# A change to a kernel

A Trainium2 kernel in Tile. Each change is traced through the code before it is run; then its result is given, and at the end why.

## The inputs

From the reference program:

~~~python
D_MODEL = 1024
BATCH = 1
SEQ = 256
DEPTH = 2
D_FF = 2816
MLA_HEADS = 8
Q_LORA = 256
KV_LORA = 128
QK_NOPE = 64
QK_ROPE = 32
V_HEAD = 64
QK_HEAD = QK_NOPE + QK_ROPE
MLA_WIDTH = MLA_HEADS * V_HEAD
ROPE_THETA = 10000.0
Q_BLOCK = 128
POOL_WINDOWS = (2, 4, 8, 16)
POOL_GROUPS = len(POOL_WINDOWS)
POOL_WIDTH = D_MODEL - MLA_WIDTH
POOL_GROUP_DIM = POOL_WIDTH // POOL_GROUPS
EVEN_IN = Q_LORA + KV_LORA + QK_ROPE + POOL_WIDTH
CHUNK = 128
SG_GROUPS = 4
SG_WIDTH = D_MODEL
SG_GROUP_DIM = SG_WIDTH // SG_GROUPS
EPS = 1e-6
N_EVEN = (DEPTH + 1) // 2
N_ODD = DEPTH // 2
MAX_POS_OFFSET = 4096
kernel_name = "hybrid_mla_pool_gmlp_macaron"
_drawn_inputs = setup_inputs
def setup_inputs(seed: int = 0) -> dict:
    key = jax.random.key(seed)
    ks = jax.random.split(key, 24)
    f32 = jnp.float32
    def nrm(k, shape, fan_in):
        return jax.random.normal(k, shape, f32) * (fan_in ** -0.5)
    def gain(k, shape):
        return 1.0 + 0.02 * jax.random.normal(k, shape, f32)
    x = jax.random.normal(ks[0], (BATCH, SEQ, D_MODEL), f32)
    offset = jax.random.randint(ks[1], (BATCH, 1), 0, MAX_POS_OFFSET, dtype=jnp.int32)
    positions = (offset + jnp.arange(SEQ, dtype=jnp.int32)[None, :]).astype(jnp.int32)
    return {
        "x": x,
        "positions": positions,
        "ffn_norm": gain(ks[2], (DEPTH, 2, D_MODEL)),
        "ffn_w_gate": nrm(ks[3], (DEPTH, 2, D_MODEL, D_FF), D_MODEL),
        "ffn_w_up": nrm(ks[4], (DEPTH, 2, D_MODEL, D_FF), D_MODEL),
        "ffn_w_down": nrm(ks[5], (DEPTH, 2, D_FF, D_MODEL), D_FF),
        "mix_norm": gain(ks[6], (DEPTH, D_MODEL)),
        "even_w_in": nrm(ks[7], (N_EVEN, D_MODEL, EVEN_IN), D_MODEL),
        "q_a_norm": gain(ks[8], (N_EVEN, Q_LORA)),
        "kv_a_norm": gain(ks[9], (N_EVEN, KV_LORA)),
        "w_uq": nrm(ks[10], (N_EVEN, Q_LORA, MLA_HEADS * QK_HEAD), Q_LORA),
        "w_ukv": nrm(ks[11], (N_EVEN, KV_LORA, MLA_HEADS * (QK_NOPE + V_HEAD)), KV_LORA),
        "q_norm": gain(ks[12], (N_EVEN, QK_HEAD)),
        "k_norm": gain(ks[13], (N_EVEN, QK_HEAD)),
        "pool_w": nrm(ks[14], (N_EVEN, POOL_GROUPS, POOL_GROUP_DIM, POOL_GROUP_DIM), POOL_GROUP_DIM),
        "pool_scale": gain(ks[15], (N_EVEN, POOL_WIDTH)),
        "even_w_out": nrm(ks[16], (N_EVEN, D_MODEL, D_MODEL), D_MODEL),
        "odd_w_in": nrm(ks[17], (N_ODD, D_MODEL, 2 * SG_WIDTH), D_MODEL),
        "sg_norm": gain(ks[18], (N_ODD, SG_WIDTH)),
        "sg_w": nrm(ks[19], (N_ODD, SG_GROUPS, CHUNK, CHUNK), CHUNK),
        "sg_b": gain(ks[20], (N_ODD, SG_GROUPS, CHUNK)),
        "odd_w_out": nrm(ks[21], (N_ODD, SG_WIDTH, D_MODEL), SG_WIDTH),
    }
def setup_inputs(seed=0):
    import zlib
    import numpy as np
    out = dict(_drawn_inputs(seed))
    spreads = {}
    factors = {'ffn_norm': 3.743,
     'mix_norm': 3.137,
     'q_a_norm': 8.0,
     'kv_a_norm': 8.0,
     'q_norm': 8.0,
     'k_norm': 8.0,
     'pool_scale': 13.556,
     'sg_norm': 44.095,
     'sg_b': 31.201}
    for name, (base, spread) in spreads.items():
        noise = np.random.default_rng([zlib.crc32(name.encode()), seed]).standard_normal(out[name].shape)
        drawn = base * np.exp(spread * noise) if base else spread * noise
        out[name] = __import__('jax').numpy.asarray(drawn.astype(out[name].dtype))
    for name, factor in factors.items():
        out[name] = (out[name] * factor).astype(out[name].dtype)
    return out
~~~

## The kernel

This version passes the check below. Parts that the changes do not touch are left out, as marked.

~~~python
from contextlib import ExitStack
import numpy as np
import concourse.bass as bass
import concourse.tile as tile
from concourse import mybir
from concourse._compat import with_exitstack
F32 = mybir.dt.float32
F32R = mybir.dt.float32r
I32 = mybir.dt.int32
AF = mybir.ActivationFunctionType
ALU = mybir.AluOpType
AX = mybir.AxisListType
P = 128
T = 256
TB = T // P
D = 1024
KD = D // P
FF = 2816
FB = 256
NB = FF // FB
H = 8
NOPE = 64
ROPE = 32
RH = ROPE // 2
QK = NOPE + ROPE
VH = 64
LAT = 416
QL = 256
KVL = 128
NG = 4
WINDOWS = (2, 4, 8, 16)
PAD = 16
CHUNK = 1024
EPS = 1e-6
NEG = -1e30
MAGIC = 12582912.0
WARM = 20
POOL_SPLITS = (9, 13, 15, 17, 18)
SPLIT = 4096.0
INV_2PI = 0.15915494309189535
PI_SAFE = 3.1415925
PAR = {}
_n = 0
for _name, _w in (("ffn", 4 * KD), ("mix", 2 * KD), ("qa", 2), ("kva", 1), ("pscale", NG),
                  ("sgn", KD), ("gq", 1), ("gk", 1)):
    PAR[_name] = _n
    _n += _w
NPAR = _n
CST = {}
_n = 0
for _name, _w in (("ident", P), ("mask", 2 * P), ("tril", P), ("invf", RH), ("invw", NG),
                  ("invc", NG * PAD)):
    CST[_name] = _n
    _n += _w
NCST = _n
def two_pi_parts():
    parts, rest = [], 2.0 * np.pi
    for _ in range(3):
        m, e = np.frexp(rest)
        part = np.ldexp(np.round(m * 2.0**12) / 2.0**12, e)
        parts.append(float(part))
        rest -= part
    parts.append(float(np.float32(rest)))
    return parts
@with_exitstack
def trunk_kernel(
    ctx: ExitStack,
    tc: tile.TileContext,
    par_x0: bass.AP,
    xT: bass.AP,
    pos: bass.AP,
    row: bass.AP,
    cst: bass.AP,
    w_gu: bass.AP,
    w_down: bass.AP,
    ew_lat: bass.AP,
    ew_p: bass.AP,
    w_uq: bass.AP,
    w_ukv: bass.AP,
    pool_w: bass.AP,
    ew_out: bass.AP,
    ow_v: bass.AP,
    ow_u: bass.AP,
    sg_w: bass.AP,
    ow_out: bass.AP,
    outT: bass.AP,
):
    nc = tc.nc
    PSUM = bass.MemoryType.PSUM
    const = ctx.enter_context(tc.tile_pool(name="const", bufs=1))
    wpool = ctx.enter_context(tc.tile_pool(name="weights", bufs=1))
    xpool = ctx.enter_context(tc.tile_pool(name="acts", bufs=1))
    spool = ctx.enter_context(tc.tile_pool(name="small", bufs=2))
    psum = ctx.enter_context(tc.tile_pool(name="psum", bufs=4, space=PSUM))
    ctx.enter_context(tc.manual_schedule())
    uid = [0]
    def nm(s):
        uid[0] += 1
        return f"{s}_{uid[0]}"
    def acc_bank():
        return psum.tile([P, 512], F32, tag="acc", name=nm("acc"))
    def rot_bank():
        return psum.tile([P, 512], F32, tag="rot", name=nm("rot"))
    def small(shape, tag, bufs=2):
        return spool.tile(shape, F32, tag=tag, name=nm(tag), bufs=bufs)
    def ffn_chunks(li):
        gu = [[w_gu[li, b, c] for c in range(4)] for b in range(NB)]
        dn = [w_down[li, b, :, :, h * 512 : (h + 1) * 512].rearrange("j p n -> p j n")
              for h in range(2) for b in range(NB)]
        return sum(gu, []) + dn
    even_in = [ew_lat[c] for c in range(4)] + [ew_p[0, 0], ew_p[0, 1], w_ukv, w_uq[0], w_uq[1],
                                               ew_p[1, 0], ew_p[1, 1]]
    even_out = [ew_out[k] for k in (7, 6, 5, 4, 0, 1, 2, 3)]
    odd_in = [ow_v[k] for k in range(KD)] + [ow_u[c, kh] for c in range(4) for kh in range(2)]
    odd_out = [ow_out[2 * j : 2 * j + 2, :, h * 512 : (h + 1) * 512].rearrange("k p n -> p k n")
               for h in range(2) for j in range(KD // 2)]
    chunks = (ffn_chunks(0) + even_in + even_out + ffn_chunks(1)
              + ffn_chunks(2) + odd_in + odd_out + ffn_chunks(3))
    shared = {len(ffn_chunks(0)) + i for i in POOL_SPLITS}
    RAW = 5
    PAIRS = 6
    LOOK = 3
    HEAD = 4
    st = {"dma": 0, "hi": 0, "split": 0, "use": 0}
    raws, pairs, open_ = {}, {}, {}
    def emit_dma():
        i = st["dma"]
        st["dma"] += 1
        n = int(np.prod(chunks[i].shape[1:]))
        r = wpool.tile([P, CHUNK], F32, tag="raw", name=f"raw_{i}", bufs=RAW)
        raws[i] = (r, n)
        if i >= HEAD:
            dst = r[:, :n]
            if len(chunks[i].shape) == 3:
                dst = dst.rearrange("p (k n) -> p k n", k=chunks[i].shape[1])
            nc.sync.dma_start(dst, chunks[i])
    def emit_hi():
        i = st["hi"]
        st["hi"] += 1
        r, n = raws.pop(i)
        hi = wpool.tile([P, CHUNK], F32R, tag="whi", name=f"whi_{i}", bufs=PAIRS)
        lo = wpool.tile([P, CHUNK], F32R, tag="wlo", name=f"wlo_{i}", bufs=PAIRS)
        pairs[i] = (hi, lo)
        open_[i] = (r, hi, lo, n)
        if i >= HEAD:
            nc.scalar.copy(hi[:, :n], r[:, :n])
    def emit_split():
        i = st["split"]
        st["split"] += 1
        r, hi, lo, n = open_.pop(i)
        if i >= HEAD:
            eng = nc.gpsimd if i in shared else nc.vector
            eng.tensor_sub(lo[:, :n], r[:, :n], hi[:, :n].bitcast(F32))
        return r, hi, lo
    def split(r, hi, lo, cs, eng):
        nc.scalar.copy(hi[:, cs], r[:, cs])
        eng.tensor_sub(lo[:, cs], r[:, cs], hi[:, cs].bitcast(F32))
    def advance(to_split, cap=None):
        def loads():
            while st["dma"] < min(st["split"] + RAW, len(chunks)):
                emit_dma()
        while st["split"] < min(to_split, len(chunks)):
            loads()
            while st["hi"] < min(max(st["split"] + 2, HEAD), cap or len(chunks), len(chunks)):
                emit_hi()
            emit_split()
        loads()
    def next_chunk(k, look=LOOK, cap=None):
        i = st["use"]
        st["use"] += 1
        advance(i + 1 + look, cap)
        hi, lo = pairs.pop(i)
        n = int(np.prod(chunks[i].shape[1:]))
        return tuple(t[:, :n].rearrange("p (k n) -> p k n", k=k) for t in (hi, lo))
    def next_chunks(n, k):
        cap = st["use"] + PAIRS
        return [next_chunk(k, min(LOOK, PAIRS - 1 - i), cap) for i in range(n)]
    def mm3(out, wh, wl, xh, xl, start, stop):
        nc.tensor.matmul(out, wl, xh, start=start, stop=False, skip_group_check=True)
        nc.tensor.matmul(out, wh, xl, start=False, stop=False, skip_group_check=True)
        nc.tensor.matmul(out, wh, xh, start=False, stop=stop, skip_group_check=True)
    def mm2(bank, wh, wl, x, start, stop):
        nc.tensor.matmul(bank[:, 0:T], wl, x[:, 1, :], start=start, stop=False, skip_group_check=True)
        nc.tensor.matmul(bank, wh, x.rearrange("p s t -> p (s t)"), start=False, stop=stop,
                         skip_group_check=True)
    par_h = const.tile([P, NPAR + KD * T], F32, name="par_h")
    par_sb = par_h[:, 0:NPAR]
    hT = par_h[:, NPAR:].rearrange("p (k t) -> p k t", k=KD)
    cst_sb = const.tile([P, NCST], F32, name="cst_sb")
    def pcol(name, i, n=1):
        o = PAR[name] + i
        return par_sb[:, o : o + n]
    def cview(name, n):
        return cst_sb[:, CST[name] : CST[name] + n]
    ident = cview("ident", P)
    ones = const.tile([P, P], F32, name="ones")
    nc.gpsimd.memset(ones, 1.0)
    ones_r = const.tile([P, P], F32R, name="ones_r")
    nc.gpsimd.tensor_copy(ones_r, ones)
    cmean = const.tile([P, 3], F32, name="cmean")
    for i, n in enumerate((D, QL, KVL)):
        nc.gpsimd.memset(cmean[:, i : i + 1], 1.0 / n)
    mhalf = const.tile([P, 16], F32, name="mhalf")
    nc.gpsimd.memset(mhalf, -0.5)
    warm = const.tile([P, 2], F32, name="warm")
    nc.gpsimd.tensor_tensor(warm[:, 1:2], ones[:, 0:1], mhalf[:, 0:1], op=ALU.pow)
    def preload(func):
        nc.scalar.activation(warm[:, 0:1], ones[:, 0:1], func)
    def rsqrt(out, x, n):
        nc.gpsimd.tensor_tensor(out, x, mhalf[:, :n], op=ALU.pow)
    class Norm:
        pass
    def norm_begin(gname, goff):
        s = Norm()
        s.gname, s.goff = gname, goff
        s.x = xpool.tile([P, KD, 2, T], F32R, tag="x", name=nm("x"), bufs=2)
        s.xl, s.xh = s.x[:, :, 0, :], s.x[:, :, 1, :]
        s.sum = None
        return s
    def norm_hi(s, k):
        nc.scalar.activation(s.xh[:, k, :], hT[:, k, :], AF.Copy, scale=pcol(s.gname, s.goff + k))
    def norm_lo(s, k):
        nc.vector.scalar_tensor_tensor(s.xl[:, k, :], hT[:, k, :], pcol(s.gname, s.goff + k),
                                       s.xh[:, k, :].bitcast(F32), op0=ALU.mult, op1=ALU.subtract)
    def norm_sq(s, k, eng=nc.gpsimd):
        sq = small([P, T], "sq", bufs=3)
        nc.scalar.activation(sq, hT[:, k, :], AF.Square)
        if s.sum is None:
            s.sum = sq
        else:
            t = small([P, T], "sqsum", bufs=3)
            eng.tensor_add(t, s.sum, sq)
            s.sum = t
    def norm_sum(s, bank):
# ... lines 235 to 242 left out
        rh = spool.tile([P, TB], F32R, tag="r_hi", name=nm("r_hi"), bufs=2)
# ... lines 244 to 246 left out
        s.dg = spool.tile([P, 2, T], F32R, tag="diag", name=nm("diag"), bufs=1)
# ... lines 248 to 251 left out
    def norm_row(s, half=False, bank=None):
        bc = (s.bank if bank is None else bank)[:, T : 2 * T]
        for tb in range(TB):
            ts = slice(tb * P, (tb + 1) * P)
# ... lines 256 to 265 left out
    def bank3(b):
        return b.rearrange("p (m t) -> p m t", m=2)
    def residual(accs, m):
        nc.vector.tensor_add(hT[:, m, :], bank3(accs[m // 2])[:, m % 2, :], hT[:, m, :])
    def add_halves(out, tmp, banks):
        for i, bank in enumerate(banks):
            nc.scalar.copy(tmp[:, i, :], bank[:, 0:T])
        for i, bank in enumerate(banks):
            nc.vector.tensor_add(out[:, i, :], bank[:, T:], tmp[:, i, :])
    def add_bank(bank, m):
        for half in (bank[:, T:], bank[:, 0:T]):
            nc.vector.tensor_add(hT[:, m, :], half, hT[:, m, :])
    def finisher(add, nxt):
        def step(m):
            if m < KD:
                add(m)
                norm_hi(nxt, m)
            if m > 0:
                norm_lo(nxt, m - 1)
                norm_sq(nxt, m - 1)
        return step
    def finish(add, nxt):
        step = finisher(add, nxt)
        for m in range(KD + 1):
            step(m)
    def out_tile(accs, m, w, a, first, last):
        ms = slice(m * P, (m + 1) * P)
        mm3(bank3(accs[m // 2])[:, m % 2, :], w[0][:, 0, ms], w[1][:, 0, ms], a[0], a[1],
            start=first and m % 2 == 0, stop=last)
    def ffn(s, nxt_args, sets, first=False):
        with tc.tile_pool(name=nm("ffn"), bufs=2) as fp:
            def gate_up(b, hooks={}):
                banks = [sets[b % 2]() for _ in range(4)]
                kk = 2
                for c in range(KD // kk):
                    if c in hooks:
                        hooks[c]()
                    wh, wl = next_chunk(kk)
                    for kc in range(kk):
                        k = c * kk + kc
                        for i, bank in enumerate(banks):
                            ms = slice(i * P, (i + 1) * P)
                            mm2(bank, wh[:, kc, ms], wl[:, kc, ms], s.x[:, k], k == 0, k == KD - 1)
                return banks
            def evacuate(banks):
                gu = fp.tile([P, 4, T], F32, tag="gu", name=nm("gu"))
                a = fp.tile([P, 4, T], F32, tag="a", name=nm("a"), bufs=1)
                add_halves(gu, a, banks)
                return gu
            pp = fp.tile([P, 2 * NB, 2, T], F32R, tag="pp", name=nm("pp"), bufs=1)
            def epilogue(b, gu):
                bc = lambda r: r.unsqueeze(1).to_broadcast([P, 2, T])
                t, p = gu[:, 0:2, :], gu[:, 2:4, :]
                nc.vector.tensor_mul(t, t, bc(s.rb))
                nc.scalar.activation(t, t, AF.Silu)
                nc.vector.tensor_mul(p, p, bc(s.rbh))
                nc.vector.tensor_mul(p, p, t)
                out = pp[:, 2 * b : 2 * b + 2]
                nc.scalar.copy(out[:, :, 1, :], p)
                nc.vector.tensor_sub(out[:, :, 0, :], p, out[:, :, 1, :].bitcast(F32))
            held = {}
            def late(b):
                epilogue(b, held.pop(b))
            def mid():
                norm_row(s, half=True, bank=sets[1]() if first else None)
                late(0)
            def squares(ks):
                for k in ks:
                    norm_sq(s, k, nc.vector)
            if first:
# ... lines 336 to 338 left out
                for b in range(3, NB):
                    hooks[b] = {1: lambda b=b: late(b - 2)}
            else:
                hooks = {1: {0: lambda: norm_sum(s, sets[0]()), 2: mid}}
            for b in range(NB):
                held[b] = evacuate(gate_up(b, hooks.get(b, {})))
                if b > 0 and not first:
                    late(b)
                if first and b == 3:
                    early_loads()
            nxt = norm_begin(*nxt_args) if nxt_args else None
            K = 2 * NB
            banks = {}
            def down(k, m, w, last=K - 1):
                ms = slice((m % 4) * P, (m % 4 + 1) * P)
                mm2(banks[m], w[0][:, k % 2, ms], w[1][:, k % 2, ms], pp[:, k], k == 0, k == last)
            def end_tile(m, w):
                for k in range(K - 6, K - 3):
                    down(k, m, w[(k - K + 6) // 2], K - 4)
                add_bank(banks[m], m)
                end = sets[1]()[:, 0:T]
                ms = slice((m % 4) * P, (m % 4 + 1) * P)
                for k in range(K - 3, K):
                    wh, wl = w[(k - K + 6) // 2]
                    mm3(end, wh[:, k % 2, ms], wl[:, k % 2, ms], pp[:, k, 1, :], pp[:, k, 0, :],
                        k == K - 3, k == K - 1)
                nc.vector.tensor_add(hT[:, m, :], end, hT[:, m, :])
                nc.sync.dma_start(outT[m], hT[:, m, :])
            def add(m):
                add_bank(banks[m], m)
                if nxt is None:
                    nc.sync.dma_start(outT[m], hT[:, m, :])
            step = finisher(add, nxt) if nxt is not None else (lambda m: add(m) if m < KD else None)
            for hf in range(2):
                ms = range(4 * hf, 4 * hf + 4)
                for m in ms:
                    banks[m] = sets[1 - hf]()
                for b in range(NB - 3 * hf):
                    w = next_chunk(2)
                    for j in range(2):
                        for m in ms:
                            down(2 * b + j, m, w)
                    if hf == 1 and b < 4:
                        step(b)
                    if first and hf == 0 and b in (1, 3):
                        late(NB - 2 + b // 2)
                    if first and hf == 0 and b == 5:
                        rope_tables()
            ws = next_chunks(3, 2)
            for m in range(4, KD):
                if nxt is None and m == KD - 1:
                    end_tile(m, ws)
                    break
# ... lines 392 to 396 left out
    row_sb = const.tile([P, 2 * ROPE + NG * P], F32, name="row_sb")
    rope_q = const.tile([P, 2, TB, ROPE], F32, name="rope_q")
    rope_k = const.tile([P, 2, TB, ROPE], F32, name="rope_k")
    def rope_tables():
        pi = small([P, TB], "posi", bufs=1)
        nc.vector.tensor_copy(pi, pi_i)
        W = TB * RH
        ang = const.tile([P, 2, TB, RH], F32, name="ang")
# ... lines 405 to 408 left out
        n = const.tile([P, 2, TB, RH], F32, name="turns")
        nh = const.tile([P, 2, TB, RH], F32, name="turns_h")
        tmp = const.tile([P, 2, TB, RH], F32, name="turns_t")
# ... lines 412 to 420 left out
        for c in two_pi_parts():
            for part in (nh, n):
                y = const.tile([P, 2, TB, RH], F32, tag="ang_y", name=nm("ang_y"), bufs=2)
# ... lines 424 to 438 left out
    pool_w_sb = const.tile([P, NG, P], F32, name="pool_w_sb")
    sg_w_sb = const.tile([P, NG, P], F32, name="sg_w_sb")
    pi_i = const.tile([P, TB], I32, name="pos_i")
    def early_loads():
        for dst, src in ((row_sb, row), (pi_i, pos), (pool_w_sb, pool_w),
                         (sg_w_sb, sg_w)):
            nc.sync.dma_start(dst, src)
        nc.gpsimd.tensor_mul(sg_w_sb, sg_w_sb, cview("tril", P).unsqueeze(1).to_broadcast([P, NG, P]))
    def even_mixer(s, nxt_args):
        with tc.tile_pool(name="even", bufs=1) as ep:
            def et(shape, tag, dt=F32, bufs=1):
                return ep.tile(shape, dt, tag=tag, name=nm(tag), bufs=bufs)
# ... lines 451 to 453 left out
            for t in (padb, sA, sB):
                nc.gpsimd.memset(t[:, :, 0:PAD], 0.0)
            lat_ps = [rot_bank(), rot_bank()]
            for c in range(4):
                wh, wl = next_chunk(2)
                for kc in range(2):
                    k = 2 * c + kc
                    for tb in range(TB):
                        ts = slice(tb * P, (tb + 1) * P)
                        mm3(lat_ps[tb][:, 0:LAT], s.xh[:, k, ts], s.xl[:, k, ts], wh[:, kc, :],
                            wl[:, kc, :], start=k == 0, stop=k == KD - 1)
            norm_sum(s, acc_bank())
            r1 = s.r
            lat = et([P, TB, LAT], "lat")
# ... lines 468 to 496 left out
            def pool_in(c, mid=None, look=LOOK):
                bank = rot_bank()
                p_ps[c] = bank
                for kh in range(2):
                    if kh == 1 and mid is not None:
                        mid()
                    wh, wl = next_chunk(4, look)
                    for k4 in range(4):
                        k = kh * 4 + k4
                        for m in range(2):
                            ms = slice(m * P, (m + 1) * P)
                            mm3(bank3(bank)[:, m, :], wh[:, k4, ms], wl[:, k4, ms], s.xh[:, k, :],
                                s.xl[:, k, :], start=k == 0 and m == 0, stop=k == KD - 1)
            ckvh, ckvl = et([P, T], "ckvh", F32R), et([P, T], "ckvl", F32R)
            cqh, cql = et([P, 2, T], "cqh", F32R), et([P, 2, T], "cql", F32R)
            def turn_lat():
                ckvT, cqT = rot_bank(), rot_bank()
                for tb in range(TB):
                    ts = slice(tb * P, (tb + 1) * P)
# ... lines 516 to 536 left out
            def pool_scaled(c):
                nc.vector.tensor_mul(padb[:, 2 * c : 2 * c + 2, PAD:], bank3(p_ps[c]),
                                     s.rb.unsqueeze(1).to_broadcast([P, 2, T]))
            def window_sums(gs, eng):
                a, b = gs[0], gs[-1] + 1
                src, steps = padb, NG - a
                for i in range(steps):
                    dst, sh = (sA, sB)[i % 2], WINDOWS[i] // 2
                    n = min(b, NG - i)
                    eng.tensor_add(dst[:, a:n, PAD:], src[:, a:n, PAD:],
                                   src[:, a:n, PAD - sh : PAD + T - sh])
                    if NG - 1 - i in gs:
                        wsum[NG - 1 - i] = dst[:, NG - 1 - i, PAD:]
                    src = dst
                    yield
            def window_edges(gs, eng):
                for g in gs:
                    i = NG - 1 - g
                    eng.tensor_mul(edge[:, g, :], wsum[g][:, 0:PAD],
                                   cview("invc", NG * PAD)[:, i * PAD : (i + 1) * PAD])
            def window_means(gs):
                for g in gs:
                    i = NG - 1 - g
                    nc.vector.scalar_tensor_tensor(wsum[g], wsum[g], 1.0 / WINDOWS[i], padb[:, g, PAD:],
                                                   op0=ALU.mult, op1=ALU.subtract)
            def window_starts(gs, eng):
                for g in gs:
                    eng.tensor_sub(wsum[g][:, 0:PAD], edge[:, g, :], padb[:, g, PAD : 2 * PAD])
            q_ps, kv_ps = {}, {}
            ukvh, ukvl = next_chunk(1, 2)
            for tb in range(TB):
                ts = slice(tb * P, (tb + 1) * P)
                for hf in range(2):
                    bank = acc_bank()
                    kv_ps[tb, hf] = bank
                    cs = slice(hf * 512, (hf + 1) * 512)
# ... lines 573 to 580 left out
            def k_stats(tb):
                sqk = et([P, H, QK], "sq", bufs=2)[:, :, 0:NOPE]
                for hf in range(2):
                    src = kv_ps[tb, hf].rearrange("p (h e) -> p h e", h=4)
                    nc.scalar.activation(sqk[:, 4 * hf : 4 * hf + 4, :], src[:, :, 0:NOPE], AF.Square)
                nc.vector.tensor_reduce(ssk[tb], sqk, axis=AX.X, op=ALU.add)
                nc.vector.tensor_scalar(ssk[tb], ssk[tb], rqk2[:, 1, tb : tb + 1], sspe[:, tb : tb + 1],
                                        op0=ALU.mult, op1=ALU.add)
            def k_pow(tb):
                rsqrt(rkh[tb], ssk[tb], H)
            def k_scale(tb):
                ka, kb = small([P, H], "ka"), small([P, H], "kb")
                nc.vector.tensor_scalar(kb, rkh[tb], r1[:, tb : tb + 1], None, op0=ALU.mult)
                nc.vector.tensor_scalar(ka, rkh[tb], rqk[:, 1, tb : tb + 1], None, op0=ALU.mult)
                kn = et([P, H, QK], "knat", bufs=2)
                nats["k", tb] = kn
                nats["kb", tb] = kb
                for hf in range(2):
                    src = kv_ps[tb, hf].rearrange("p (h e) -> p h e", h=4)
                    nc.vector.tensor_mul(kn[:, 4 * hf : 4 * hf + 4, 0:NOPE], src[:, :, 0:NOPE],
                                         ka[:, 4 * hf : 4 * hf + 4].unsqueeze(2).to_broadcast([P, 4, NOPE]))
            def k_pe(tb):
                nc.gpsimd.tensor_mul(nats["k", tb][:, :, NOPE:],
                                     kro[:, tb, :].unsqueeze(1).to_broadcast([P, H, ROPE]),
                                     nats["kb", tb].unsqueeze(2).to_broadcast([P, H, ROPE]))
            def v_out(tb):
                for hf in range(2):
                    src = kv_ps[tb, hf].rearrange("p (h e) -> p h e", h=4)
                    nc.scalar.activation(v_sb[:, tb, 4 * hf : 4 * hf + 4, :], src[:, :, NOPE:],
                                         AF.Copy, scale=rqk[:, 1, tb : tb + 1])
            def q_out(tb):
                qn = et([P, H, QK], "qnat", bufs=2)
                nats["q", tb] = qn
                for hf in range(2):
                    src = q_ps[tb, hf][:, 0 : 4 * QK].rearrange("p (h e) -> p h e", h=4)
                    nc.scalar.copy(qn[:, 4 * hf : 4 * hf + 4, :], src)
            def q_rope(tb):
                qr = nats["q", tb][:, :, NOPE:QK]
                cb = lambda i, a, b: rope_q[:, i, tb, a:b].unsqueeze(1).to_broadcast([P, H, b - a])
                t1 = et([P, H, ROPE], "qro_1")
                t2 = et([P, H, ROPE], "qro_2")
                nc.gpsimd.tensor_mul(t2[:, :, 0:RH], qr[:, :, RH:ROPE], cb(1, 0, RH))
                nc.gpsimd.tensor_mul(t2[:, :, RH:ROPE], qr[:, :, 0:RH], cb(1, RH, ROPE))
                nc.gpsimd.tensor_mul(t1, qr, cb(0, 0, ROPE))
                nc.gpsimd.tensor_add(qr, t1, t2)
            def q_squares(tb):
                sqq = et([P, H, QK], "sq", bufs=2)
                nats["sq", tb] = sqq
                nc.scalar.activation(sqq, nats["q", tb], AF.Square)
            def q_sum(tb):
                nc.vector.tensor_reduce(ssq[tb], nats["sq", tb], axis=AX.X, op=ALU.add)
                nc.vector.tensor_scalar(ssq[tb], ssq[tb], rqk2[:, 0, tb : tb + 1], EPS, op0=ALU.mult,
                                        op1=ALU.add)
            def q_scale(tb):
                rsqrt(rqh[:, tb, :], ssq[tb], H)
                nc.gpsimd.tensor_scalar(rqh[:, tb, :], rqh[:, tb, :], rqk[:, 0, tb : tb + 1],
                                        float(QK) ** -0.5, op0=ALU.mult, op1=ALU.mult)
# ... lines 638 to 650 left out
            window_means((0, 1))
            uq = [next_chunk(1, 1), next_chunk(1, 1)]
            for tb in range(TB):
                ts = slice(tb * P, (tb + 1) * P)
                for hf in range(2):
                    bank = rot_bank()
                    q_ps[tb, hf] = bank
                    cs = slice(hf * 4 * QK, (hf + 1) * 4 * QK)
# ... lines 659 to 677 left out
            comb = xpool.tile([P, KD, 2, T], F32R, tag="x", name="comb", bufs=2)
            cl, ch = comb[:, :, 0, :], comb[:, :, 1, :]
            def pool_mix(c, bank):
                todo = [(2 * c + m, KD - 1 - 2 * c - m, bank3(bank)[:, m, :]) for m in range(2)]
                for g, k, dst in todo:
                    nc.tensor.matmul(dst, pool_w_sb[:, NG - 1 - g, :], wsum[g], start=True, stop=True)
                for g, k, src in todo:
                    nc.scalar.activation(ch[:, k, :], src, AF.Copy, scale=pcol("pscale", NG - 1 - g))
                for g, k, src in todo:
                    nc.vector.scalar_tensor_tensor(cl[:, k, :], src, pcol("pscale", NG - 1 - g),
                                                   ch[:, k, :].bitcast(F32), op0=ALU.mult,
                                                   op1=ALU.subtract)
            mix_ps = acc_bank()
            accs = [acc_bank() for _ in range(4)]
            nxt = norm_begin(*nxt_args)
            todo = []
            look_of = {7: 1, 6: 1, 5: 2, 4: 3, 0: 3, 1: 3, 2: 4, 3: 3}
            def queue(k):
                w = []
                for m in range(KD):
                    todo.append((k, m, w))
            def fill(n):
                for _ in range(min(n, len(todo))):
                    k, m, w = todo.pop(0)
                    if not w:
                        w.append(next_chunk(1, look_of[k]))
                    out_tile(accs, m, w[0], (ch[:, k, :], cl[:, k, :]), k == 7, k == 3)
            for k in (7, 6, 5, 4):
                queue(k)
            def turn_qk(tb):
                for name, dst, gain in (("q", qT, "gq"), ("k", kT, "gk")):
                    for hf in range(2):
                        bank = rot_bank()
                        for h4 in range(4):
                            nc.tensor.transpose(bank[0:QK, h4 * P : (h4 + 1) * P],
                                                nats[name, tb][:, 4 * hf + h4, :], ident)
                        d = dst[0:QK, 4 * hf : 4 * hf + 4, tb * P : (tb + 1) * P]
                        b4 = bank[0:QK].rearrange("p (h t) -> p h t", h=4)
                        g = pcol(gain, 0)[0:QK]
                        if hf == 0:
                            nc.scalar.activation(d, b4, AF.Copy, scale=g)
                        else:
                            nc.vector.tensor_scalar(d, b4, g, None, op0=ALU.mult)
            pool_mix(0, mix_ps)
            turn_qk(0)
            q_sum(1)
            q_scale(1)
            fill(2)
            turn_qk(1)
            advance(st["use"] + 1)
            fill(6)
            mask = cview("mask", 2 * P)
            soft, tr, on = {}, {}, {}
            def scores(h):
                if h >= H:
                    return
                bank = rot_bank()
                nc.tensor.matmul(bank[:, 0:P], qT[0:QK, h, 0:P], kT[0:QK, h, 0:P], start=True, stop=True)
                nc.tensor.matmul(bank[:, P : 3 * P], qT[0:QK, h, P:T], kT[0:QK, h, :], start=True,
                                 stop=True)
                sm = et([P, 3 * P], "sm", bufs=2)
                mx = small([P, TB], "mx")
                nc.vector.tensor_tensor_reduce(sm[:, 0:P], bank[:, 0:P], mask[:, P : 2 * P], 1.0,
                                               4 * NEG, ALU.add, ALU.max, mx[:, 0:1])
                nc.vector.tensor_tensor_reduce(sm[:, P : 3 * P], bank[:, P : 3 * P], mask, 1.0,
                                               4 * NEG, ALU.add, ALU.max, mx[:, 1:2])
                nb = small([P, TB], "nb")
                nc.vector.scalar_tensor_tensor(nb, mx, -1.0, rqh[:, :, h], op0=ALU.mult, op1=ALU.mult)
                soft[h] = (sm, nb)
            def exps(h):
                if h >= H:
                    return
                sm, nb = soft[h]
                sums = small([P, TB], "sums", bufs=3)
                for qb, cs in ((0, slice(0, P)), (1, slice(P, 3 * P))):
                    nc.scalar.activation(sm[:, cs], sm[:, cs], AF.Exp, bias=nb[:, qb : qb + 1],
                                         scale=rqh[:, qb, h : h + 1], accum_out=sums[:, qb : qb + 1])
                soft[h] = (sm, sums)
            def turn(h):
                if h >= H:
                    return
                sm, sums = soft.pop(h)
                rs = small([P, TB], "rs", bufs=3)
                nc.vector.reciprocal(rs, sums)
                bank = rot_bank()
                for i in range(3):
                    nc.tensor.transpose(bank[:, i * P : (i + 1) * P], sm[:, i * P : (i + 1) * P], ident)
                pT = et([P, 3 * P], "pT", bufs=2)
                nc.scalar.copy(pT, bank[:, 0 : 3 * P])
                tr[h] = (bank, pT, rs)
            def values(h):
                bank, pT, rs = tr.pop(h)
                o = bank[:, 3 * P :].rearrange("p (b e) -> p b e", b=TB)
                nc.tensor.matmul(o[:, 0, :], pT[:, 0:P], v_sb[:, 0, h, :], start=True, stop=True)
                nc.tensor.matmul(o[:, 1, :], pT[:, P : 2 * P], v_sb[:, 0, h, :], start=True, stop=False)
                nc.tensor.matmul(o[:, 1, :], pT[:, 2 * P : 3 * P], v_sb[:, 1, h, :], start=False,
                                 stop=True)
                j = h // 2
                if h % 2 == 0:
                    on[j] = et([P, TB, P], "on", bufs=2)
                e = (h % 2) * VH
                nc.vector.tensor_mul(on[j][:, :, e : e + VH], o, rs.unsqueeze(2).to_broadcast([P, TB, VH]))
                if h % 2 == 1:
                    on[j] = (bank, on[j])
            def pair_out(j):
                bank, o = on.pop(j)
                for qb in range(TB):
                    nc.tensor.transpose(bank[:, qb * P : (qb + 1) * P], o[:, qb, :], ident)
                nc.scalar.copy(ch[:, j, :], bank[:, 0:T])
                nc.vector.tensor_sub(cl[:, j, :], bank[:, 0:T], ch[:, j, :].bitcast(F32))
                queue(j)
            scores(0)
            exps(0)
            for _ in steps23:
                pass
            window_edges((2, 3), nc.vector)
            fill(3)
            scores(1)
            exps(1)
            window_means((2, 3))
            window_starts((2, 3), nc.vector)
            fill(3)
            turn(0)
            fill(1)
            for h in range(H):
                scores(h + 2)
                if h % 2 == 0 and h > 0:
                    pair_out(h // 2 - 1)
                if h == 0:
                    pool_mix(1, rot_bank())
                values(h)
                turn(h + 1)
                exps(h + 2)
                fill(4 if h < 6 else 3)
            fill(5)
            pair_out(H // 2 - 1)
            preload(AF.Silu)
            fill(2 * KD * 4)
            finish(lambda m: residual(accs, m), nxt)
        return nxt
    def odd_mixer(s, nxt_args):
        with tc.tile_pool(name="odd", bufs=1) as op:
            def ot(shape, tag, dt=F32, bufs=1):
                return op.tile(shape, dt, tag=tag, name=nm(tag), bufs=bufs)
            v_ps = [[rot_bank() for _ in range(2)] for _ in range(TB)]
            for k in range(KD):
                wh, wl = next_chunk(1)
                for tb in range(TB):
                    ts = slice(tb * P, (tb + 1) * P)
                    for hf in range(2):
                        cs = slice(hf * 512, (hf + 1) * 512)
                        mm3(v_ps[tb][hf], s.xh[:, k, ts], s.xl[:, k, ts], wh[:, 0, cs], wl[:, 0, cs],
                            start=k == 0, stop=k == KD - 1)
            norm_sum(s, acc_bank())
            v_sb = ot([P, TB, D], "v_sb")
            ss = small([P, TB, 2], "vss")
            for tb in range(TB):
                for hf in range(2):
                    vs = v_sb[:, tb, hf * 512 : (hf + 1) * 512]
                    nc.scalar.activation(vs, v_ps[tb][hf], AF.Gelu_apprx_tanh, scale=s.r[:, tb : tb + 1])
                    junk = ot([P, 512], "vsq", bufs=2)
                    nc.vector.tensor_tensor_reduce(junk, vs, vs, 1.0, 0.0, ALU.mult, ALU.add,
                                                   ss[:, tb, hf : hf + 1])
            rv = small([P, TB], "rv")
            nc.vector.tensor_add(rv, ss[:, :, 0], ss[:, :, 1])
            nc.vector.tensor_scalar(rv, rv, 1.0 / D, EPS, op0=ALU.mult, op1=ALU.add)
            rvr = small([P, TB], "rvr")
            rsqrt(rvr, rv, TB)
            wt = ot([P, TB, NG, P], "wt")
            for n in range(TB):
                nc.vector.tensor_scalar(wt[:, n], sg_w_sb, rvr[:, n : n + 1], None, op0=ALU.mult)
            u_sb = ot([P, KD, T], "u_sb")
            zz = xpool.tile([P, KD, 2, T], F32R, tag="x", name="zz", bufs=2)
            zl, zh = zz[:, :, 0, :], zz[:, :, 1, :]
            mixed, zs = {}, {}
            def u_block(c, mid=lambda: None, end=lambda: None):
                banks = [acc_bank() for _ in range(2)]
                for kh in range(2):
                    if kh == 1:
                        mid()
                    wh, wl = next_chunk(4)
                    for k4 in range(4):
                        k = kh * 4 + k4
                        for m in range(2):
                            ms = slice(m * P, (m + 1) * P)
                            mm2(banks[m], wh[:, k4, ms], wl[:, k4, ms], s.x[:, k], k == 0, k == KD - 1)
                end()
                t = ot([P, 2, T], "ut", bufs=2)
                add_halves(t, ot([P, 2, T], "ua"), banks)
                nc.vector.tensor_mul(t, t, s.rb.unsqueeze(1).to_broadcast([P, 2, T]))
                nc.scalar.activation(u_sb[:, 2 * c : 2 * c + 2, :], t, AF.Gelu_apprx_tanh)
            def mix_block(c):
                bank = rot_bank() if c < NG - 1 else acc_bank()
                mixed[c] = bank
                for m in range(2):
                    ct = 2 * c + m
                    for n in range(TB):
                        nc.tensor.matmul(bank3(bank)[:, m, n * P : (n + 1) * P],
                                         v_sb[:, n, ct * P : (ct + 1) * P], wt[:, n, c, :],
                                         start=True, stop=True)
            def gate(c):
                bank = mixed.pop(c)
                bias = row_sb[:, 2 * ROPE + c * P : 2 * ROPE + (c + 1) * P]
                z = ot([P, 2, T], "z", bufs=2)
                for m in range(2):
                    nc.vector.scalar_tensor_tensor(
                        z[:, m, :].rearrange("p (n t) -> p n t", n=TB),
                        bank3(bank)[:, m, :].rearrange("p (n t) -> p n t", n=TB), pcol("sgn", 2 * c + m),
                        bias.unsqueeze(1).to_broadcast([P, TB, P]), op0=ALU.mult, op1=ALU.add)
                nc.vector.tensor_mul(z, z, u_sb[:, 2 * c : 2 * c + 2, :])
                nc.scalar.copy(zh[:, 2 * c : 2 * c + 2, :], z)
                zs[c] = z
            def gate_lo(c):
                cs = slice(2 * c, 2 * c + 2)
                nc.vector.tensor_sub(zl[:, cs, :], zs.pop(c), zh[:, cs, :].bitcast(F32))
            u_block(0, end=lambda: norm_row(s, bank=rot_bank()))
            for c in range(1, NG):
                def mid():
                    mix_block(c - 1)
                    gate(c - 1)
                u_block(c, mid)
                gate_lo(c - 1)
            nxt = norm_begin(*nxt_args)
            banks = {}
            def out(k, m, w):
                ms = slice((m % 4) * P, (m % 4 + 1) * P)
                mm2(banks[m], w[0][:, k % 2, ms], w[1][:, k % 2, ms], zz[:, k], k == 0, k == KD - 1)
            step = finisher(lambda m: add_bank(banks[m], m), nxt)
            for m in range(4):
                banks[m] = rot_bank()
            for j in range(KD // 2):
                w = next_chunk(2)
                if j == 1:
                    gate_lo(NG - 1)
                for k in (2 * j, 2 * j + 1):
                    for m in range(4):
                        out(k, m, w)
                if j == 0:
                    mix_block(NG - 1)
                    gate(NG - 1)
            for m in range(4, KD):
                banks[m] = acc_bank()
            w = next_chunk(2)
            for k in range(2):
                for m in range(4, KD):
                    out(k, m, w)
            ws = next_chunks(3, 2)
            for m in range(4):
                step(m)
            for m in range(4, KD):
                for k in range(2, KD):
                    out(k, m, ws[k // 2 - 1])
                step(m)
            step(KD)
        return nxt
    const.tile([P, 88], F32, name="align")
    spool.tile([P, 8], F32, tag="align", name="align_small", bufs=1)
    wu = const.tile([P, T], mybir.dt.bfloat16, name="wu")
    nc.vector.memset(wu, 0.0)
    warm_ps = acc_bank()
    nc.scalar.dma_start(par_h[:, 0 : NPAR + T], par_x0)
    nc.scalar.dma_start(hT[:, 1, :], xT[0])
    preload(AF.Silu)
    for _ in range(WARM):
        nc.tensor.matmul(warm_ps[:, 0:T], wu[:, 0:P], wu, start=True, stop=True)
    s = norm_begin("ffn", 0)
    head = []
    for c in range(HEAD):
        emit_dma()
        for k in (2 * c, 2 * c + 1):
            if k > 0 and k % 2 == 0:
                nc.sync.dma_start(hT[:, k : k + 2, :], xT[k - 1 : k + 1].rearrange("k p t -> p k t"))
            w = FB if k == 0 else 2 * FB
            for o in range((k % 2) * 2 * FB, (k % 2 + 1) * 2 * FB, w):
                nc.sync.dma_start(raws[c][0][:, o : o + w], chunks[c][:, o : o + w])
                head.append((k, c, slice(o, o + w)))
    for _ in range(HEAD):
        emit_hi()
    parts = [emit_split() for _ in range(HEAD)]
    seen = set()
    for k, c, cs in head:
        if k not in seen:
            if k == 0:
                nc.vector.tensor_scalar(s.xh[:, k, :], hT[:, k, :], pcol(s.gname, s.goff), None,
                                        op0=ALU.mult)
            else:
                norm_hi(s, k)
            norm_lo(s, k)
        split(*parts[c], cs, nc.vector)
        seen.add(k)
    s = ffn(s, ("mix", 0), (acc_bank, rot_bank), first=True)
    s = even_mixer(s, ("ffn", KD))
    s = ffn(s, ("ffn", 2 * KD), (rot_bank, acc_bank))
    s = ffn(s, ("mix", KD), (acc_bank, rot_bank))
    s = odd_mixer(s, ("ffn", 3 * KD))
    ffn(s, None, (rot_bank, acc_bank))
def _lay_out(inp):
    f = np.float32
    a = {k: np.asarray(v) for k, v in inp.items()}
    c = np.ascontiguousarray
    out = {}
    xT = c(a["x"].reshape(T, D).T).reshape(KD, P, T)
    def cols(v):
        return v.reshape(-1, P).T
    one = np.ones((ROPE,), f)
    def head_gain(g):
        return np.concatenate([g[:NOPE], one, np.ones((P - QK,), f)]).reshape(P, 1)
    par = np.concatenate([
        cols(a["ffn_norm"]), cols(a["mix_norm"]), cols(a["q_a_norm"]), cols(a["kv_a_norm"]),
        cols(a["pool_scale"]), cols(a["sg_norm"]), head_gain(a["q_norm"][0]),
        head_gain(a["k_norm"][0])], axis=1)
    out["par_x0"] = c(np.concatenate([par, xT[0]], axis=1))
    out["xT"] = c(xT[1:])
    out["pos"] = c(a["positions"].reshape(TB, P).T)
    rowv = np.concatenate([a["q_norm"][0, NOPE:], a["k_norm"][0, NOPE:], a["sg_b"].reshape(-1)])
    out["row"] = c(np.broadcast_to(rowv, (P, rowv.size)))
    i = np.arange(P)
    tri = np.where(i[None, :] <= i[:, None], 0.0, NEG).astype(f)
    mask = np.concatenate([np.zeros((P, P), f), tri], axis=1)
    tril = (i[:, None] <= i[None, :]).astype(f)
    invf = (np.float32(10000.0) ** (-np.arange(0, ROPE, 2, dtype=f) / np.float32(ROPE))).astype(f)
    invw = np.array([1.0 / w for w in WINDOWS], f)
    invc = np.concatenate([1.0 / np.minimum(np.arange(PAD) + 1, w) for w in WINDOWS]).astype(f)
    rows = np.concatenate([invf, invw, invc])
    out["cst"] = c(np.concatenate([np.eye(P, dtype=f), mask, tril,
                                   np.broadcast_to(rows, (P, rows.size))], axis=1))
    def tiles(w, kk, n):
        K, N = w.shape
        return w.reshape(K // (P * kk), kk, P, N // n, n).transpose(3, 0, 2, 1, 4).reshape(
            N // n, K // (P * kk), P, kk * n)
    gate, up = a["ffn_w_gate"].reshape(4, D, FF), a["ffn_w_up"].reshape(4, D, FF)
    gu = np.stack([gate.reshape(4, D, NB, FB), up.reshape(4, D, NB, FB)], axis=3)
    gu = gu.reshape(4, 4, 2, P, NB, 2 * FB).transpose(0, 4, 1, 3, 2, 5)
    out["w_gu"] = c(gu).reshape(4, NB, 4, P, 4 * FB)
    out["w_down"] = c(a["ffn_w_down"].reshape(4, NB, 2, P, D))
    e = a["even_w_in"][0]
    p0 = QL + KVL + ROPE
    ep = np.concatenate([e[:, p0 + g * P : p0 + (g + 1) * P] for g in (3, 2, 1, 0)], axis=1)
    out["ew_lat"] = c(tiles(e[:, 0:p0], 2, LAT)[0])
    out["ew_p"] = c(tiles(ep, 4, 256))
    out["w_uq"] = c(a["w_uq"].reshape(2, P, H * QK))
    out["w_ukv"] = c(a["w_ukv"].reshape(P, H * (NOPE + VH)))
    out["pool_w"] = c(a["pool_w"][0].transpose(1, 0, 2))
    out["ew_out"] = c(a["even_w_out"].reshape(KD, P, D))
    o = a["odd_w_in"][0]
    out["ow_v"] = c(o[:, D:].reshape(KD, P, D))
    out["ow_u"] = c(tiles(o[:, :D], 4, 256))
    out["sg_w"] = c(a["sg_w"][0].transpose(2, 0, 1))
    out["ow_out"] = c(a["odd_w_out"].reshape(KD, P, D))
    return out
def kernel(**inputs):
    import concourse.bacc as _bacc
    from concourse.bass_utils import run_bass_kernel_spmd as _run
    arrays = _lay_out(inputs)
    nc = _bacc.Bacc("TRN2", target_bir_lowering=False, num_devices=1)
    args = [nc.dram_tensor(k, v.shape, mybir.dt.from_np(v.dtype), kind="ExternalInput").ap()
            for k, v in arrays.items()]
    args.append(nc.dram_tensor("outT", (KD, P, T), F32, kind="ExternalOutput").ap())
    with tile.TileContext(nc) as tc:
        trunk_kernel(tc, *args)
    r = _run(nc, [arrays], core_ids=[0])
# ... lines 1039 to 1041 left out
~~~

## The check

Each version is built for the chip and then run in the instruction-level simulator with its race detector on. The run must end, and the outputs must be finite and agree with the reference within bounds. A version can fail by a data race, a semaphore race, a deadlock, NaN or inf, wrong values, a read of memory that it has not written, or a refusal by the build. The simulator fills memory that was never written with NaN and refuses most reads of bytes that still belong to an earlier tile. Tile gives a tile its slot at its first write; tiles of one tag take their slots in the order in which the code first writes them, while other ready work may be reordered; a deadlock over slots is found when the kernel is built.

## Change 1, to the kernel above

~~~diff
--- before.py
+++ after.py
@@ -36,6 +36,7 @@
 MAGIC = 12582912.0
 WARM = 20
 POOL_SPLITS = (9, 13, 15, 17, 18)
+OUT_ORDER = ((0, 0), (0, 1), (0, 2), (1, 0), (0, 3), (1, 1), (1, 2), (1, 3))
 SPLIT = 4096.0
 INV_2PI = 0.15915494309189535
 PI_SAFE = 3.1415925
@@ -113,7 +114,7 @@
     even_out = [ew_out[k] for k in (7, 6, 5, 4, 0, 1, 2, 3)]
     odd_in = [ow_v[k] for k in range(KD)] + [ow_u[c, kh] for c in range(4) for kh in range(2)]
     odd_out = [ow_out[2 * j : 2 * j + 2, :, h * 512 : (h + 1) * 512].rearrange("k p n -> p k n")
-               for h in range(2) for j in range(KD // 2)]
+               for h, j in OUT_ORDER]
     chunks = (ffn_chunks(0) + even_in + even_out + ffn_chunks(1)
               + ffn_chunks(2) + odd_in + odd_out + ffn_chunks(3))
     shared = {len(ffn_chunks(0)) + i for i in POOL_SPLITS}
@@ -796,7 +797,7 @@
             exps(1)
             window_means((2, 3))
             window_starts((2, 3), nc.vector)
-            fill(3)
+            fill(4)
             turn(0)
             fill(1)
             for h in range(H):
@@ -903,24 +904,20 @@
                 ms = slice((m % 4) * P, (m % 4 + 1) * P)
                 mm2(banks[m], w[0][:, k % 2, ms], w[1][:, k % 2, ms], zz[:, k], k == 0, k == KD - 1)
             step = finisher(lambda m: add_bank(banks[m], m), nxt)
-            for m in range(4):
-                banks[m] = rot_bank()
-            for j in range(KD // 2):
+            for hf, j in OUT_ORDER[:5]:
+                ms = range(4 * hf, 4 * hf + 4)
+                if j == 0:
+                    for m in ms:
+                        banks[m] = acc_bank() if hf else rot_bank()
                 w = next_chunk(2)
                 if j == 1:
                     gate_lo(NG - 1)
                 for k in (2 * j, 2 * j + 1):
-                    for m in range(4):
+                    for m in ms:
                         out(k, m, w)
-                if j == 0:
+                if hf == 0 and j == 0:
                     mix_block(NG - 1)
                     gate(NG - 1)
-            for m in range(4, KD):
-                banks[m] = acc_bank()
-            w = next_chunk(2)
-            for k in range(2):
-                for m in range(4, KD):
-                    out(k, m, w)
             ws = next_chunks(3, 2)
             for m in range(4):
                 step(m)
~~~

### Trace

**Step 1. The hunks.**
- New constant `OUT_ORDER`, eight `(h, j)` pairs.
- `odd_out` is built in `OUT_ORDER` order. It touches the DRAM source order and the `raw`, `whi`, `wlo` contents, with unchanged shapes.
- In `even_mixer`, `fill(3)` becomes `fill(4)` before `turn(0)`. One more `out_tile` is issued there, touching the `accs` banks and `ch`, `cl`.
- In `odd_mixer`, the loop over four `j` plus the separate block for m = 4..7, k = 0,1 becomes one loop over `OUT_ORDER[:5]`. It touches four `rot` banks, four `acc` banks, `gate_lo`, `mix_block` and `gate`.

**Step 2. Do producer and consumer agree on the chunk order?**
The stream is (0,0), (0,1), (0,2), (1,0), (0,3), (1,1), (1,2), (1,3), and each pair occurs once. The loop consumes the first five in that order with `w = next_chunk(2)`. `ws = next_chunks(3, 2)` then takes (1,1), (1,2), (1,3). The closing loop reads `ws[k // 2 - 1]`: k = 2,3 gives ws[0], j = 1; k = 4,5 gives ws[1], j = 2; k = 6,7 gives ws[2], j = 3. Within a chunk, the row is `k % 2` and the column `(m % 4) * P`, while the half comes from `h * 512`. For hf = 1, m = 4..7 maps to columns 0..511 of the second half. Contents and indices agree.

**Step 3. Chunk slots.**
Is the number or position of chunk uses altered? There are still five single uses and a group of three, so `st["use"]` runs through the same numbers. With base index B, use B+3 advances splits to B+7 and hi copies to B+7 inclusive at the last split. `whi` of B+7 takes the slot of B+1, whose matmuls were emitted two trips earlier. For the group, `cap = st["use"] + PAIRS` with use = B+5 holds hi copies below B+11. B+10 takes the slot of B+4, which is (0,3), and its matmuls come before `next_chunks`. All releases precede the writers that need them.

**Step 4. The new loop by hand.**
- (0,0): `j == 0`, `ms` = 0..3, four `rot_bank()`. k = 0,1 is issued, then `mix_block(3)` into an acc bank, then `gate(3)`.
- (0,1): `gate_lo(NG - 1)`, then k = 2,3.
- (0,2): k = 4,5.
- (1,0): `ms` = 4..7, four `acc_bank()`, k = 0,1. The guard `hf == 0 and j == 0` prevents a second `mix_block` and `gate`.
- (0,3): k = 6,7, with stop at k = 7.

`j == 1` occurs once in the first five, so `zs.pop(3)` runs once, after `gate(3)` has set `zs[3]`. The inner `ms` in `out` is local, so the new `ms` range does not disturb it.

**Step 5. Are the operands written before their reads?**
k = 6,7 reads `zz` from block 3. `zh` is written in `gate(3)` after (0,0) and `zl` in `gate_lo(3)` at (0,1), both before (0,3). k = 4,5 reads block 2, whose `gate(2)` ran in `mid` of `u_block(3)` and whose `gate_lo(2)` followed it. At (1,0) only block 0 is read. Tile tracks these as RAW dependencies and generates the waits.

**Step 6. Acc banks taken earlier: a deadlock or an overwrite?**
The acc tag has four slots. Recent first writes in order are: `u_block(2)` two, `u_block(3)` two, `mixed[3]` one, which replaces the first of block 2. m = 4 therefore takes the second slot of block 2, m = 5 and m = 6 those of block 3, and m = 7 that of `mixed[3]`. The block banks are last read by `add_halves`, emitted in `u_block`. `mixed[3]` is last read by the two `scalar_tensor_tensor` of `gate(3)`, emitted after (0,0).

Could the Vector queue wait on a PE instruction behind (1,0)? `gate(3)` needs `mix_block(3)` and `u_sb` from `u_block(3)`, all earlier on PE. The splits between need `whi`, `wlo` slots released by chunks already used, as in step 3. `step(0)`, which reads (0,3)'s results, is emitted only after the whole loop. No cycle arises; the wait for m = 7 is met by earlier work.

**Step 7. Accumulation groups.**
Interleaving (1,0) between (0,2) and (0,3) leaves eight groups open at once. The Trainium skill's PSUM page says a `first_mm` clears the bits of its whole bank, so two groups open at once in one bank and quadrant that each use `first_mm` would be harmed. Here each m owns a full [P, 512] bank: four rot and four acc, eight in all, which is all of PSUM. `start` at k == 0 for m = 4..7 touches only acc banks. In `mm2` the start matmul covers `bank[:, 0:T]` and clears the bank, then the full-width matmul adds in the first half and overwrites the second, as needed. Stop comes at k = 7 for both halves.

Does anything else need a ninth bank while these are open? `norm_sum`'s bank was read long before. The next `ffn` asks for rot banks first, after `step(0..3)` emit `add_bank`. Nothing is requested in between.

**Step 8. `nxt` buffer.**
The third `x` tile is first written in `step(0)`'s `norm_hi`. It takes the slot of `s.x`, last read in `u_block(3)`. The new loop reads only `zz`, so this stays clear.

**Step 9. `fill(4)` in the even mixer.**
`todo` starts with k = 7, 6, 5, 4, eight tiles each. Consumed before the head loop: 2 + 6 + 3 + 4 + 1 = 16, where it was 15. Does the sixteenth reach k = 5, whose `ch` is written only by `pool_mix(1, ...)` at h = 0? `pool_mix(c)` writes k = 7 − 2c − m, so c = 0 gives 7 and 6, c = 1 gives 5 and 4. Entries 0..15 are exactly k = 7 and k = 6. The margin is zero, but it holds: k = 5 starts at `fill(4)` of h = 0, after `pool_mix(1)`.

**Step 10. Later fills.**
Counts after each head: 20, 24, 28, 32, 36, 40, 43, 46; then `fill(5)` gives 51. Old: 19, 23, 27, 31, 35, 39, 42, 45, 50. Chunk boundaries: entry 16 is taken at h = 0, 24 at h = 2, 32 at h = 4, 40 at h = 6, 48 in `fill(5)`, the same fill in both versions. So each `next_chunk(1, look_of[k])` stays in the same call. Entries for k = 0..3 exist only after `pair_out` calls `queue(j)`; 32 are available through h = 1, and 24 are used, so the list never runs short.

`accs` flags: start for k = 7 with even m, already past in the first eight. The added tile k = 6, m = 6 goes into `accs[3]`, which already holds k = 7 partial sums, and `ch[:, 6, :]` was written by `pool_mix(0)`. Partial sums are only reordered in time, not in k.

**Step 11. Left-out lines.**
Parts of `ffn`, `norm_row` and `norm_sum` are not printed; the change alters none of their inputs or bank order, so no guess is needed.

**Step 12. Weighing.**
No fault was found. The riskiest new access is the k = 0 matmul into `banks[7]` at (1,0), which reuses the bank of `mixed[3]`. `gate(NG - 1)`, emitted at (0,0), closes it. The second is the sixteenth out tile, closed by the k = 6 write in `pool_mix(0, mix_ps)`. The forecast is that the version passes.

Verdict before the run: it passes the check (chance of passing: 95 in 100).

### Result

The version passed the check. It also gave the right result on a Trainium2 chip.

## Why change 1 passed

A near version read memory that it had not written, or went out of bounds:

~~~text
RuntimeError: Attempt to read data for sbuf tensor comb_2449 (id: 386) accessed memory that's potentially conflicting with
  - x_2_120 (line 217, id: 20)
~~~

From that version to this one:

~~~diff
--- before.py
+++ after.py
@@ -798,5 +798,5 @@
             window_means((2, 3))
             window_starts((2, 3), nc.vector)
-            fill(5)
+            fill(4)
             turn(0)
             fill(1)
~~~

The tightest place is `fill(4)`. `todo` is queued as k = 7, 6, 5, 4 with eight tiles each. Before the head loop the fills take 2 + 6 + 3 + 4 + 1 = 16, exactly all of k = 7 and k = 6. `pool_mix(0, mix_ps)` has written those two parts of `comb`. The parts for k = 5 and k = 4 are written only by `pool_mix(1, rot_bank())`, at h = 0 inside the loop, before that trip's fill.

The near version has `fill(5)`, so 17 tiles are taken. The seventeenth, from `fill(1)`, is k = 5, m = 0, and its matmuls read `ch[:, 5, :]` and `cl[:, 5, :]` ahead of any write in program order. `comb` is the third tile of tag "x" with `bufs=2`, so it has the slot of the first, `x_2`. Those bytes still belonged to `x_2`, and the message names `comb_2449` against `x_2_120`. The deciding rule, that a read must follow a write in the emitted order, rests on the code's order and the message.

In `odd_mixer`, the source list and the loop share `OUT_ORDER`, and each of the eight open sums has its own bank. That meets the Trainium skill's PSUM rule that a `first_mm` clears bits over its whole bank.

The trace in hindsight. The forecast was right. Step 9 decided it: it counted 16 tiles, matched them to k = 7 and 6, and said "The margin is zero, but it holds", which the near version's message confirms. The counts in step 10, the slot chain in step 6 ending with m = 7 on the bank of `mixed[3]`, and the `whi` slots in step 3 all agree with the code. Step 11 named only some of the left-out lines: it passed over those of `rope_tables` and `even_mixer`. The omission did no harm, because `fill` is defined after all of them and so none of them adds to the count. Step 12 ranked the reuse of the bank of `mixed[3]` above the zero-margin fill, though the fill was the nearer danger. The pass in the simulator and on the chip settles the doubt over the interleaved sums.

To carry over. When a change moves more queued matmul work ahead of a point, sum all fill counts up to each producer and compare the total with the entries whose operands are already written. A later tile in a reused slot otherwise gets read before its own write.
